# A change to a kernel

A Trainium2 kernel in raw Bass. Each change is traced through the code before it is run; then its result is given, and at the end why.

## The inputs

From the reference program:

~~~python
D_MODEL = 1024
BATCH = 1
SEQ = 256
DEPTH = 2
CONV_WIDTH = D_MODEL // 2
CONV_K = 3
N_HEADS = 8
QK_NOPE_DIM = 64
QK_ROPE_DIM = 32
V_HEAD_DIM = 64
QK_HEAD_DIM = QK_NOPE_DIM + QK_ROPE_DIM
Q_LORA_RANK = 256
KV_LORA_RANK = 128
ROPE_THETA = 10000.0
Q_BLOCK = 128
N_BRANCHES = 2
IN_COLS = 3 * CONV_WIDTH + Q_LORA_RANK + KV_LORA_RANK + QK_ROPE_DIM + N_BRANCHES * D_MODEL
N_EXPERTS = 16
N_GROUPS = 4
EXPERTS_PER_GROUP = N_EXPERTS // N_GROUPS
TOP_K = 2
D_EXPERT = 256
D_SHARED = 256
EPS = 1e-6
kernel_name = "hybrid_conv_mla_grouped_moe_adaln_encoder"
_drawn_inputs = setup_inputs
def setup_inputs(seed: int = 0) -> dict:
    key = jax.random.key(seed)
    ks = jax.random.split(key, 32)
    f32 = jnp.float32
    def nrm(k, shape, fan_in, mult=1.0):
        return jax.random.normal(k, shape, f32) * (mult * fan_in ** -0.5)
    def gain(k, shape):
        return 1.0 + 0.02 * jax.random.normal(k, shape, f32)
    x = jax.random.normal(ks[0], (BATCH, SEQ, D_MODEL), f32)
    c = jax.random.normal(ks[1], (BATCH, D_MODEL), f32)
    offset = jax.random.randint(ks[2], (BATCH, 1), 0, SEQ, dtype=jnp.int32)
    positions = jnp.broadcast_to(jnp.arange(SEQ, dtype=jnp.int32)[None, :], (BATCH, SEQ)) + offset
    L = DEPTH
    return {
        'x': x,
        'c': c,
        'positions': positions,
        'w_ada': nrm(ks[3], (L, D_MODEL, 6 * D_MODEL), D_MODEL, 0.5),
        'b_ada': 0.01 * jax.random.normal(ks[4], (L, 6 * D_MODEL), f32),
        'g_mix': gain(ks[5], (L, D_MODEL)),
        'g_ffn': gain(ks[6], (L, D_MODEL)),
        'w_in': nrm(ks[7], (L, D_MODEL, IN_COLS), D_MODEL),
        'conv_w': nrm(ks[8], (L, CONV_K, CONV_WIDTH), CONV_K),
        'g_q_a': gain(ks[9], (L, Q_LORA_RANK)),
        'w_uq': nrm(ks[10], (L, Q_LORA_RANK, N_HEADS * QK_HEAD_DIM), Q_LORA_RANK),
        'g_kv_a': gain(ks[11], (L, KV_LORA_RANK)),
        'w_ukv': nrm(ks[12], (L, KV_LORA_RANK, N_HEADS * (QK_NOPE_DIM + V_HEAD_DIM)), KV_LORA_RANK),
        'g_qn': gain(ks[13], (L, QK_HEAD_DIM)),
        'g_kn': gain(ks[14], (L, QK_HEAD_DIM)),
        'w_conv_out': nrm(ks[15], (L, CONV_WIDTH, D_MODEL), CONV_WIDTH),
        'w_attn_out': nrm(ks[16], (L, N_HEADS * V_HEAD_DIM, D_MODEL), N_HEADS * V_HEAD_DIM),
        'w_o': nrm(ks[17], (L, D_MODEL, D_MODEL), D_MODEL),
        'w_router': nrm(ks[18], (D_MODEL, N_EXPERTS), D_MODEL),
        'b_router': 0.01 * jax.random.normal(ks[19], (N_EXPERTS,), f32),
        'w_e_gate': nrm(ks[20], (L, N_EXPERTS, D_MODEL, D_EXPERT), D_MODEL),
        'w_e_up': nrm(ks[21], (L, N_EXPERTS, D_MODEL, D_EXPERT), D_MODEL),
        'w_e_down': nrm(ks[22], (L, N_EXPERTS, D_EXPERT, D_MODEL), D_EXPERT),
        'w_s_gate': nrm(ks[23], (L, D_MODEL, D_SHARED), D_MODEL),
        'w_s_up': nrm(ks[24], (L, D_MODEL, D_SHARED), D_MODEL),
        'w_s_down': nrm(ks[25], (L, D_SHARED, D_MODEL), D_SHARED),
    }
def setup_inputs(seed=0):
    import zlib
    import numpy as np
    out = dict(_drawn_inputs(seed))
    spreads = {}
    factors = {'g_q_a': 8.0, 'g_kv_a': 5.121, 'g_qn': 8.0, 'g_kn': 8.0}
    for name, (base, spread) in spreads.items():
        noise = np.random.default_rng([zlib.crc32(name.encode()), seed]).standard_normal(out[name].shape)
        drawn = base * np.exp(spread * noise) if base else spread * noise
        out[name] = __import__('jax').numpy.asarray(drawn.astype(out[name].dtype))
    for name, factor in factors.items():
        out[name] = (out[name] * factor).astype(out[name].dtype)
    return out
~~~

## The kernel

This version passes the check below. Parts that the changes do not touch are left out, as marked.

~~~python
from contextlib import ExitStack
import numpy as np
import concourse.bass as bass
from concourse import mybir
from concourse.alu_op_type import AluOpType as ALU
ACT = mybir.ActivationFunctionType
AX = mybir.AxisListType
F32 = mybir.dt.float32
BF16 = mybir.dt.bfloat16
I32 = mybir.dt.int32
P = 128
EPS = 1e-6
ROPE_THETA = 10000.0
BANK = 512
SLOTS = 64
CHUNK = 4096
RING = 5
class Signal:
    def __init__(self, sem, per_layer=1):
        self.sem, self.per_layer = sem, per_layer
    def __call__(self, layer, n=1):
        return self.sem, layer * self.per_layer + n
def trunk(nc, x, c, positions, w_ada, b_ada, g_mix, g_ffn, w_in, conv_w, g_q_a, w_uq, g_kv_a, w_ukv,
          g_qn, g_kn, w_conv_out, w_attn_out, w_o, w_router, b_router, w_e_gate, w_e_up, w_e_down,
          w_s_gate, w_s_up, w_s_down, out):
    _, S, D = x.shape
    L = w_in.shape[0]
    CW = w_conv_out.shape[1]
    QR, KR = w_uq.shape[1], w_ukv.shape[1]
    E, F = w_e_gate.shape[1], w_e_gate.shape[3]
    DH = g_qn.shape[1]
    NH = w_uq.shape[2] // DH
# ... lines 33 to 39 left out
    C = D // P
    NB = CW // P
    LAT = QR + KR + RD
    QB = QR // P
    PAIRS = E // 2
    GROUPS = S // SLOTS
    EXTRAS = 8
    assert 2 * S // SLOTS <= EXTRAS
    ITERS = EXTRAS // 2
    SCALE = DH ** -0.5
    FC = F // P
    UNITS = 22
# ... lines 52 to 55 left out
    o_ga = o_lat + LAT
    o_gb = o_ga + D
    with ExitStack() as ctx:
# ... lines 59 to 62 left out
        ring = sb("ring", [P, RING, CHUNK])
# ... lines 64 to 106 left out
        extra_expert = sb("extra_expert", [P, EXTRAS], I32)
# ... lines 108 to 124 left out
        qk = part(5128, T, 2, NH, DH)
# ... lines 126 to 128 left out
        qkT = part(10760, 2, 2, S)
# ... lines 130 to 149 left out
        s_act = part(16896, FC, S)
        aT = part(17408, FC, P)
# ... lines 152 to 165 left out
        psum = ctx.enter_context(nc.psum_tensor("psum", [P, 8, BANK], F32))
        slot_loaded = [signal(f"slot{i}_loaded") for i in range(RING)]
# ... lines 168 to 186 left out
        mod_ready = signal("mod_columns_ready")
# ... lines 188 to 205 left out
        unit_psum = signal("unit_in_psum", UNITS)
# ... lines 207 to 212 left out
        gb_tanh = signal("gate_b_tanh", 4)
        qkT_psum = signal("qk_turned", NH)
        qkT_ready = signal("qkT_ready", NH)
# ... lines 216 to 247 left out
        gu_psum = signal("gate_up_in_psum", PAIRS)
        tanh_ready = signal("expert_tanh_ready", PAIRS)
        act_ready = signal("expert_act_ready", PAIRS)
        aT_psum = signal("expert_act_turned", PAIRS)
        aT_ready = signal("aT_ready", PAIRS)
        down_psum = signal("down_in_psum", 2 * PAIRS)
        y_act = signal("y_by_scalar", PAIRS)
        y_dve = signal("y_by_vector", PAIRS)
        added_psum = signal("added_to_tokens", PAIRS)
        moe_psum = signal("moe_out_in_psum")
        moe_added = signal("moe_added", 1)
        extras_ready = signal("extras_listed")
        x_loaded_w = signal("extra_weights_loaded")
# ... lines 261 to 275 left out
        x_free = signal("extra_pass_done")
        chunks, number = [], {}
# ... lines 278 to 304 stand in the diff
                chunk((f"wo{i}", l), [(0, C, w_o[l, :, i * BANK:(i + 1) * BANK].rearrange("(c p) n -> p c n", p=P))],
                      mix_psum(l, 2 + 2 * i))
            if l + 1 < L:
# ... lines 308 to 320 stand in the diff
            n = number[key]
            return slot_loaded[n % RING].sem, 16 * len(pieces_before(n))
        def pieces_before(n):
            return [q for i in range(n % RING, n + 1, RING) for q in chunks[i][0]]
        PRM = {}
        at = 0
        for l in range(L):
            for name, n in (("g_mix", C), ("g_ffn", C), ("g_q_a", QB), ("g_kv_a", 1), ("conv", 3 * NB)):
                PRM[name, l] = at
                at += n
        PRM["c"] = at
        NROWS = at + C
# ... lines 333 to 335 left out
        sh_of = lambda l, which: mod_cols[:, l % 2, 0, 0:C] if which == 0 else mod_cols[:, l % 2, 1, C:2 * C]
        block = ctx.enter_context(nc.Block())
# ... lines 338 to 366 stand in the diff
                    dst = ring[:, n % RING, :].rearrange("p (k n) -> p k n", k=k)[:, :, a:a + width]
                    sp.dma_start(dst, src).then_inc(slot_loaded[n % RING].sem, 16)
                for l in range(L):
                    if n == number["cc", l]:
                        if l:
                            sp.wait_ge(*up_psum(l - 1, 2 * T))
                        sp.dma_start(uq_sb, w_uq[l].rearrange("(c p) n -> p c n", p=P)).then_inc(latw_loaded.sem, 16)
                        sp.dma_start(ukv_sb, w_ukv[l]).then_inc(latw_loaded.sem, 16)
                    if n == number["shared", l]:
                        if l:
# ... lines 377 to 384 stand in the diff
        @block.gpsimd
        def _(gp):
# ... lines 387 to 407 left out
            def gates(l, which):
                gp.wait_ge(*ada_row_ready(0, 3 * l + 2 + which))
                if l:
                    gp.wait_ge(*(mix_added if which == 0 else moe_added)(l - 1))
                first = 0 if which == 0 else 2
                for j in range(2):
                    q = 32 * (first + j)
                    ins = gp.partition_broadcast(gate_rows[:, which, j * BANK:(j + 1) * BANK], ada_row[q:q + 1, :], P)
                    if j == 0:
                        link(ins)
                ins.then_inc(gate_ready.sem, 1)
# ... lines 419 to 431 stand in the diff
        def _(act):
            for l in range(L):
# ... lines 434 to 450 left out
            def load_bias(s):
                if s >= 2:
                    act.wait_ge(*ada_row_ready(0, s - 1))
                for j in range(4):
                    a = ((s % 3) * 4 + j) * BANK
                    act.dma_start(ada_bias[32 * j:32 * j + 32, s % 2, :],
                                  b_ada[s // 3, a:a + BANK].partition_broadcast(32)) \
                        .then_inc(bias_loaded[s % 2].sem, 16)
            def mod_columns(s, bank):
                act.wait_ge(*ada_turned(0, s + 1))
                src = psum[:, bank, :].rearrange("p (b j r) -> p j b r", b=4, r=32)[:, :, :, 0]
                nc.scalar.activation(mod_cols[:, (s // 3) % 2, s % 3, :].rearrange("p (j b) -> p j b", b=4), src,
                                     ACT.Identity).then_inc(mod_ready.sem, 1)
                if s + 2 < 3 * L:
                    load_bias(s + 2)
            def square_x(l, which):
                if which:
                    act.wait_ge(*mix_added(l))
                elif l:
# ... lines 470 to 493 left out
            mod_columns(0, 7)
            for l in range(L):
# ... lines 496 to 503 stand in the diff
                                         accum_out=sumsq[:, t, 0:1])
                    nc.scalar.activation(unused[:, t, QR:], psum[:, 2 + t, QR:QR + KR], ACT.Square,
                                         accum_out=sumsq[:, t, 1:2]).then_inc(lat_squares.sem, 1)
                def copy_cc(j):
                    act.wait_ge(*unit_psum(l, 2 * j + 1))
# ... lines 509 to 518 left out
                for n, (t, what, bank) in enumerate(((0, "q", 2), (0, "kv", 4), (1, "q", 6), (1, "kv", 2))):
                    act.wait_ge(*up_psum(l, n + 1))
                    if what == "q":
                        flat = qk[:, t, 0].rearrange("p h d -> p (h d)")
                        nc.scalar.activation(flat[:, 0:BANK], psum[:, bank, :], ACT.Identity)
                        nc.scalar.activation(flat[:, BANK:], psum[:, bank + 1, 0:NH * DH - BANK], ACT.Identity) \
                            .then_inc(qkv_copied.sem, 1)
                    else:
                        src = psum[:, bank:bank + 2, :].rearrange("p b (h d) -> p (b h) d", d=ND + VD)
                        nc.scalar.activation(qk[:, t, 1, :, 0:ND], src[:, :, 0:ND], ACT.Identity)
                        nc.scalar.activation(v_sb[:, t, :, :], src[:, :, ND:], ACT.Identity) \
                            .then_inc(qkv_copied.sem, 1)
                def square_qk(t):
# ... lines 532 to 535 left out
                    nc.scalar.activation(sq[:, :, :], qk[:, t].rearrange("p a h d -> p (a h) d"), ACT.Square) \
                        .then_inc(qk_squares.sem, 1)
                def copy_ya(j):
                    act.wait_ge(*unit_psum(l, 7 + j))
                    nc.scalar.activation(merged[:, 2 * j:2 * j + 2, :].rearrange("p c s -> p (c s)"),
                                         psum[:, j % 2, :], ACT.Identity, scale=0.5).then_inc(ya_ready.sem, 1)
                def tanh_unit(n):
                    act.wait_ge(*unit_psum(l, n + 1))
# ... lines 544 to 549 left out
                    else:
                        j = n - 14
                        nc.scalar.activation(tanh_b[:, 2 * j:2 * j + 2, :].rearrange("p c s -> p (c s)"),
                                             psum[:, n % 2, :], ACT.Tanh, scale=0.5).then_inc(gb_tanh.sem, 1)
# ... lines 554 to 558 left out
                copy_ya(3)
                tanh_unit(10)
                def copy_qkT(h):
# ... lines 562 to 568 stand in the diff
                    if h + 1 < NH:
                        copy_qkT(h + 1)
                    act.wait_ge(*bias_ready(l, h + 1))
# ... lines 572 to 574 left out
                        ins = nc.scalar.activation(probs[:, h % 2, t, :], psum[:, 4 + h % 2, t * S:(t + 1) * S], ACT.Exp,
                                                   bias=bias_m[:, h % 2, t:t + 1], scale=SCALE,
                                                   accum_out=denom[:, h % 2, t:t + 1])
# ... lines 578 to 591 stand in the diff
                    mod_columns(3 * l + 3, 7)
                act.wait_ge(*router_psum(l))
                nc.scalar.activation(router_out[0:E, :], psum[0:E, 5, 0:S], ACT.Identity).then_inc(router_copied.sem, 1)
# ... lines 595 to 600 left out
                for n in range(0, 2 * C, 2):
                    half, q = divmod(n, C)
# ... lines 603 to 610 left out
                def copy_y(i):
                    act.wait_ge(*down_psum(l, 2 * i + 1))
                    nc.scalar.activation(y[:, 0:BANK], psum[:, 7, :], ACT.Identity).then_inc(y_act.sem, 1)
                for i in range(PAIRS + 1):
                    if i < PAIRS:
                        act.wait_ge(*gu_psum(l, i + 1))
                        nc.scalar.activation(e_tanh[:, i % 2, :], psum[:, 4 + i % 2, 0:F], ACT.Tanh, scale=0.5) \
                            .then_inc(tanh_ready.sem, 1)
                    if i >= 1:
                        act.wait_ge(*aT_psum(l, i))
                        nc.scalar.activation(aT.rearrange("p c s -> p (c s)"), psum[:, 6, 0:FC * P], ACT.Identity) \
# ... lines 622 to 624 left out
                listed = act.value_load(n_extras[0:1, 0:1], min_val=0, max_val=EXTRAS)
                before = act.value_load(passes_before[0:1, 0:1], min_val=0, max_val=L * ITERS)
                with act.Fori(0, ITERS) as j:
                    with act.If(listed > 2 * j):
# ... lines 629 to 638 left out
                        nc.scalar.activation(e_tanh[:, 0, :], psum[:, 7, 0:F], ACT.Tanh, scale=0.5) \
                            .then_inc(x_tanh.sem, 1)
                        act.wait_ge(x_aT_psum.sem, j + before + 1)
                        nc.scalar.activation(aT.rearrange("p c s -> p (c s)"), psum[:, 6, 0:FC * P],
                                             ACT.Identity).then_inc(x_aT.sem, 1)
                        act.wait_ge(x_down.sem, j + before + 1)
                        nc.scalar.activation(y[:, 0:BANK], psum[:, 4, :], ACT.Identity).then_inc(x_y_act.sem, 1)
        @block.vector
        def _(ve):
# ... lines 648 to 675 left out
            turn = 1.5 * 2.0 ** 23
# ... lines 677 to 682 left out
            link(nc.vector.tensor_scalar(angle[:, 2], angle[:, 1], turn, None, ALU.add))
            link(nc.vector.tensor_scalar(angle[:, 1], angle[:, 2], -turn, None, ALU.add))
# ... lines 685 to 691 left out
            def mean_squares(l, n, outs):
                for k, (dst, src, width) in enumerate(outs):
                    ins = nc.vector.tensor_scalar(dst, src, 1.0 / width, EPS, ALU.mult, ALU.add)
# ... lines 695 to 702 left out
            def add_bias(s, bank):
                ve.wait_ge(*ada_sums(0, 4 * s + 4))
                ve.wait_ge(bias_loaded[s % 2].sem, 64 * (s // 2 + 1))
                if s:
                    ve.wait_ge(*ada_turned(0, s))
                    if s % 3 == 0:
                        ve.wait_ge(*gate_ready(s // 3 - 1, 2))
                    elif s % 3 == 2:
                        ve.wait_ge(*gate_ready(s // 3, 1))
                nc.vector.tensor_tensor(ada_row[:, :], psum[:, bank, :], ada_bias[:, s % 2, :], ALU.add) \
                    .then_inc(ada_row_ready.sem, 1)
            def gains(s):
                l, k = divmod(s, 3)
                ve.wait_ge(*mod_ready(0, s + 1))
# ... lines 717 to 730 left out
            norm_x(0, 0)
            add_bias(0, 7)
            gains(0)
# ... lines 734 to 740 stand in the diff
                for t in range(T):
                    nc.vector.tensor_scalar(lat_n[:, t, 0:QR], psum[:, 2 + t, 0:QR], rstd[:, t:t + 1], None, ALU.mult)
                    nc.vector.tensor_scalar(lat_n[:, t, QR:], psum[:, 2 + t, QR:QR + KR], rstd[:, T + t:T + t + 1],
                                            None, ALU.mult)
                    nc.vector.tensor_copy(qk[:, t, 1, :, ND:],
# ... lines 746 to 749 left out
                for j in range(2):
                    ve.wait_ge(*cc_ready(l, j + 1))
                    ve.wait_ge(*unit_psum(l, 2 * j + 2))
# ... lines 753 to 766 left out
                for j in range(2):
                    ve.wait_ge(*unit_psum(l, 5 + j))
                    nc.vector.tensor_tensor(yc[:, 2 * j:2 * j + 2, :], psum[:, j, :].rearrange("p (c s) -> p c s", c=2),
                                            yc[:, 2 * j:2 * j + 2, :], ALU.mult).then_inc(conv_ready.sem, 1)
                for t in range(T):
                    ve.wait_ge(*qk_squares(l, t + 1))
                    link(nc.vector.tensor_reduce(rstd[:, :], sq[:, :, :], AX.X, ALU.add))
                    mean_squares(l, 3 + t, [(mean_sq[:, :], rstd[:, :], DH)])
                    flat = qk[:, t].rearrange("p a h d -> p (a h) d")
                    link(nc.vector.tensor_tensor(flat, flat, rstd[:, :].unsqueeze(2).broadcast_to([P, 2 * NH, DH]),
                                                 ALU.mult))
                    for a in range(2):
                        ins = nc.vector.tensor_tensor(qk[:, t, a], qk[:, t, a],
                                                      head_gain[:, l, a, :].unsqueeze(1).broadcast_to([P, NH, DH]),
# ... lines 781 to 787 left out
                    for dst, a, b in ((tmp[0], x1, cos), (tmp[1], x2, sin), (tmp[2], x2, cos), (tmp[3], x1, sin)):
                        ins = nc.vector.tensor_tensor(dst, a, b, ALU.mult)
# ... lines 790 to 802 left out
                for h in range(NH):
# ... lines 804 to 811 left out
                        ins = nc.vector.tensor_scalar(probs[:, h % 2, t, :], probs[:, h % 2, t, :],
                                                      denom[:, h % 2, t:t + 1], None, ALU.mult)
# ... lines 814 to 824 stand in the diff
                    ve.wait_ge(*unit_psum(l, 19 + j))
                    ve.wait_ge(*gb_tanh(l, j + 1))
                    nc.vector.scalar_tensor_tensor(out=cc_tmp[:, j % 2, :],
# ... lines 828 to 834 left out
                def add_gated(which, sig, order, done):
                    ve.wait_ge(*gate_ready(l, which + 1))
                    for n, (t, half) in enumerate(order):
# ... lines 838 to 840 left out
                        xs = x_sb[:, t, half * BANK:(half + 1) * BANK]
                        link(nc.vector.tensor_tensor(tmp, psum[:, 2 * t + half, :],
                                                     gate_rows[:, which, half * BANK:(half + 1) * BANK], ALU.mult))
# ... lines 844 to 847 left out
                if l + 1 < L:
                    add_bias(3 * l + 3, 7)
                modulate_half(l, 1)
                if l + 1 < L:
# ... lines 852 to 911 left out
                for n in range(1, 2 * C, 2):
                    half, q = divmod(n, C)
# ... lines 914 to 921 left out
                def list_extras():
# ... lines 923 to 950 left out
                    nc.vector.tensor_copy(extra_expert[:, :], expert_f)
                    for src, dst in ((slot_of, slot_x), (combine, combine_x)):
                        for t in range(T):
# ... lines 954 to 956 left out
                            link(nc.vector.tensor_reduce(dst[:, t, :], scratch_e, AX.X, ALU.add))
# ... lines 958 to 967 left out
                for i in range(PAIRS + 1):
                    if i == 2:
                        list_extras()
                    if i < PAIRS:
                        ve.wait_ge(*tanh_ready(l, i + 1))
                        a = e_act[:, i % 2, :]
                        link(nc.vector.scalar_tensor_tensor(out=a, in0=e_tanh[:, i % 2, :], scalar=1.0,
                                                            in1=psum[:, 4 + i % 2, 0:F], op0=ALU.add, op1=ALU.mult))
                        nc.vector.scalar_tensor_tensor(out=a, in0=a, scalar=0.5, in1=psum[:, 4 + i % 2, F:2 * F],
                                                       op0=ALU.mult, op1=ALU.mult).then_inc(act_ready.sem, 1)
                    if i >= 1:
                        ve.wait_ge(*down_psum(l, 2 * i))
                        nc.vector.tensor_copy(y[:, BANK:], psum[:, 6, :]).then_inc(y_dve.sem, 1)
                ve.wait_ge(*extras_ready(l))
                listed = ve.value_load(n_extras[0:1, 0:1], min_val=0, max_val=EXTRAS)
                before = ve.value_load(passes_before[0:1, 0:1], min_val=0, max_val=L * ITERS)
                with ve.Fori(0, ITERS) as j:
                    with ve.If(listed > 2 * j):
                        for t in range(T):
                            for k in range(2):
                                ins = nc.vector.tensor_scalar(onehot_x[:, t, k, :], slot_id[:, :],
                                                              slot_x[:, t, bass.ds(2 * j + k, 1)], None, ALU.is_equal)
                        ins.then_inc(x_onehot.sem, 1)
                        ve.wait_ge(x_onehot.sem, j + before + 1)
                        for t in range(T):
                            for k in range(2):
                                ins = nc.vector.tensor_scalar(weighted_x[:, t, k, :], onehot_x[:, t, k, :],
                                                              combine_x[:, t, bass.ds(2 * j + k, 1)], None, ALU.mult)
# ... lines 996 to 1004 left out
                        nc.vector.scalar_tensor_tensor(out=e_act[:, 0, :], in0=e_tanh[:, 0, :], scalar=1.0,
                                                       in1=psum[:, 7, 0:F], op0=ALU.add, op1=ALU.mult) \
                            .then_inc(x_act1.sem, 1)
                        ve.wait_ge(x_act1.sem, j + before + 1)
                        nc.vector.scalar_tensor_tensor(out=e_act[:, 0, :], in0=e_act[:, 0, :], scalar=0.5,
                                                       in1=psum[:, 7, F:2 * F], op0=ALU.mult, op1=ALU.mult) \
                            .then_inc(x_act.sem, 1)
                        ve.wait_ge(x_down.sem, j + before + 1)
                        nc.vector.tensor_copy(y[:, BANK:], psum[:, 5, :]).then_inc(x_y_dve.sem, 1)
                ve.wait_ge(*moe_psum(l))
                add_gated(1, moe_psum, [(t, h) for t in range(T) for h in range(2)], moe_added)
        @block.tensor
# ... lines 1017 to 1024 stand in the diff
                        q = 2 * i + k
                        for j in range(4):
                            ins = nc.tensor.matmul(psum[32 * j:32 * j + 32, bank, :], c_act[:, q, :],
                                                   w[:, k, j * BANK:(j + 1) * BANK], start=q == 0, stop=q == C - 1)
                    ins.then_inc(ada_sums.sem, 1)
            def ada_turn(s, bank):
                pe.wait_ge(*ada_row_ready(0, s + 1))
                for b in range(4):
                    ins = turn(psum[:, bank, b * P:(b + 1) * P], ada_row[:, b * P:(b + 1) * P])
                ins.then_inc(ada_turned.sem, 1)
            def turn_x(l, which):
                pe.wait_ge(*xn_ready(l, which + 1))
                for b in range(4):
                    for k in range(2):
                        for t in range(T):
                            q = 2 * b + k
                            ins = turn(psum[:, 3 + b, k * S + t * P:k * S + (t + 1) * P], xn[:, t, q * P:(q + 1) * P])
                    ins.then_inc(xnT_ready.sem, 1)
            def unit(l, n, w, src, k, a):
# ... lines 1044 to 1050 left out
                ins.then_inc(unit_psum.sem, 1)
            def bank_emptied(l, n):
# ... lines 1053 to 1063 left out
                if p < 18:
                    return gb_tanh(l, p - 13)
                return yb_gated(l, p - 17)
            pe.wait_ge(*consts(0, 6))
            pe.wait_ge(params_loaded.sem, 16 * (7 * L + 3 + T))
            turn(psum[:, 6, 0:NROWS], rows[0:NROWS, :]).then_inc(cols_psum.sem, 1)
            pe.wait_ge(*c_ready(0))
# ... lines 1071 to 1082 stand in the diff
                w = slot(("lat", l), C)
                for t in range(T):
                    for q in range(C):
# ... lines 1086 to 1093 left out
                for t in range(T):
                    pe.wait_ge(*lat_ready(l, t + 1))
                    for b in range(QB + 1):
                        ins = turn(psum[:, 4 + t, b * P:(b + 1) * P], lat_n[:, t, b * P:(b + 1) * P])
# ... lines 1098 to 1100 left out
                def up_q(t, bank):
                    for a, n in ((0, BANK), (BANK, NH * DH - BANK)):
                        for q in range(QB):
                            ins = nc.tensor.matmul(psum[:, bank + a // BANK, 0:n], latT[:, q, t * P:(t + 1) * P],
                                                   uq_sb[:, q, a:a + n], start=q == 0, stop=q == QB - 1)
                    ins.then_inc(up_psum.sem, 1)
                def up_kv(t, bank):
                    for a in range(2):
                        ins = nc.tensor.matmul(psum[:, bank + a, :], latT[:, QB, t * P:(t + 1) * P],
                                               ukv_sb[:, a * BANK:(a + 1) * BANK], start=True, stop=True)
# ... lines 1111 to 1118 stand in the diff
                conv_unit(4, "cb", 0)
                pe.wait_ge(*qkv_copied(l, 1))
                up_kv(1, 2)
# ... lines 1122 to 1125 left out
                    unit(l, 6 + j, slot(("conv", l), NB), yc, NB, j * S)
                def gate_unit(n):
                    key = ("ga%d" if n < 14 else "gb%d") % ((n - 10) % 4 // 2)
# ... lines 1129 to 1139 stand in the diff
                    if h:
                        pe.wait_ge(*pT_ready(l, h))
                    for k in range(T):
                        for t in range(T):
                            ins = turn(psum[:, 6, k * S + t * P:k * S + (t + 1) * P],
# ... lines 1145 to 1159 left out
                for h in range(NH):
                    if h + 1 < NH:
                        turn_qk(h + 1)
                    pe.wait_ge(*qkT_ready(l, h + 1))
                    if h >= 2:
                        pe.wait_ge(*exp_done(l, h - 1))
                    for t in range(T):
                        ins = nc.tensor.matmul(psum[:, 4 + h % 2, t * S:(t + 1) * S],
                                               qkT[0:DH, h % 2, 0, t * P:(t + 1) * P], qkT[0:DH, h % 2, 1, :],
                                               start=True, stop=True)
# ... lines 1170 to 1192 stand in the diff
                pe.wait_ge(*mod_ready(0, 3 * l + 3))
                for half in range(2):
                    pe.wait_ge(*loaded((f"wo{half}", l)))
                    w = slot((f"wo{half}", l), C)
                    for t in range(T):
                        for q in range(C):
                            ins = nc.tensor.matmul(psum[:, 2 * t + half, :], merged[:, q, t * P:(t + 1) * P], w[:, q, :],
                                                   start=q == 0, stop=q == C - 1)
                        ins.then_inc(mix_psum.sem, 1)
                if l + 1 < L:
                    ada_products(3 * l + 3, 7)
                turn_x(l, 1)
                if l + 1 < L:
                    ada_turn(3 * l + 3, 7)
# ... lines 1207 to 1214 left out
                def shared_block(m, bank, sig=None):
                    for q in range(C):
                        ins = nc.tensor.matmul(psum[:, bank, (m % FC) * S:(m % FC + 1) * S], w[:, q, m * P:(m + 1) * P],
# ... lines 1218 to 1222 left out
                for t in range(T):
                    ins = turn(psum[:, 6, t * E:(t + 1) * E], router_out[0:E, t * P:(t + 1) * P])
# ... lines 1225 to 1228 left out
                if l + 1 < L:
                    pe.wait_ge(*mod_ready(0, 3 * l + 4))
# ... lines 1231 to 1239 left out
                for t in range(T):
                    for half in range(2):
                        for q in range(FC):
                            ins = nc.tensor.matmul(psum[:, 2 * t + half, :], s_act[:, q, t * P:(t + 1) * P],
                                                   sdown_sb[:, q, half * BANK:(half + 1) * BANK],
# ... lines 1245 to 1248 left out
                for n in range(2 * C):
                    half, q = divmod(n, C)
# ... lines 1251 to 1258 left out
                for b in range(4):
                    pe.wait_ge(*(hE_act if b % 2 == 0 else hE_dve)(l, (2 * C - 4 + b) // 2 + 1))
                    for k in range(2):
                        for t in range(T):
                            j = 2 * b + k
                            ins = turn(psum[:, 4 + b, k * S + t * P:k * S + (t + 1) * P],
                                       weighted[:, t, 2 * j:2 * j + 2, :].rearrange("p e s -> p (e s)"))
                    ins.then_inc(combT_psum.sem, 1)
                def gate_up(i):
                    pe.wait_ge(*loaded(("gu", l, 2 * i)))
                    pe.wait_ge(*loaded(("gu", l, 2 * i + 1)))
                    if i >= 2:
                        pe.wait_ge(*act_ready(l, i - 1))
                    elif i == 0:
                        pe.wait_ge(*combT_act(l, 2))
                        pe.wait_ge(*combT_dve(l, 2))
                    for q in range(C):
                        for k in range(2):
                            ins = nc.tensor.matmul(psum[k * SLOTS:(k + 1) * SLOTS, 4 + i % 2, :], hE[:, q, 2 * i + k, :],
                                                   slot(("gu", l, 2 * i + k), C)[:, q, :], start=q == 0,
                                                   stop=q == C - 1)
                    ins.then_inc(gu_psum.sem, 1)
                def turn_act(i):
# ... lines 1282 to 1284 left out
                    for q in range(FC):
                        ins = turn(psum[:, 6, q * P:(q + 1) * P], e_act[:, i % 2, q * P:(q + 1) * P])
                    ins.then_inc(aT_psum.sem, 1)
                def down(i):
                    pe.wait_ge(*loaded(("down", l, i)))
                    pe.wait_ge(*aT_ready(l, i + 1))
                    w = slot(("down", l, i), 2 * FC)
                    if i:
                        pe.wait_ge(*y_act(l, i))
                    for half in range(2):
                        for q in range(FC):
                            for k in range(2):
                                ins = nc.tensor.matmul(psum[k * SLOTS:(k + 1) * SLOTS, 7 - half, :],
                                                       aT[:, q, k * SLOTS:(k + 1) * SLOTS],
                                                       w[:, k * FC + q, half * BANK:(half + 1) * BANK],
                                                       start=q == 0, stop=q == FC - 1)
                        ins.then_inc(down_psum.sem, 1)
                def add_tokens(i):
                    pe.wait_ge(*y_act(l, i + 1))
                    pe.wait_ge(*y_dve(l, i + 1))
                    for t in range(T):
                        for half in range(2):
                            ins = nc.tensor.matmul(psum[:, 2 * t + half, :], combT[:, i, t * P:(t + 1) * P],
                                                   y[:, half * BANK:(half + 1) * BANK], start=False,
                                                   stop=i == PAIRS - 1)
                    ins.then_inc(added_psum.sem, 1)
                for i in range(PAIRS + 2):
                    if i < PAIRS:
                        gate_up(i)
                    if 1 <= i <= PAIRS:
# ... lines 1315 to 1317 left out
                    if 1 <= i <= PAIRS:
                        down(i - 1)
                if l == 0:
                    turn(psum[:, 7, 0:P], ident[:, :]).then_inc(x_free.sem, 1)
# ... lines 1322 to 1328 stand in the diff
                        for q in range(C):
                            for t in range(T):
                                ins = nc.tensor.matmul(psum[:, 4 + q % 2, (q // 2) * P:(q // 2 + 1) * P],
# ... lines 1332 to 1336 left out
                        for t in range(T):
                            ins = turn(psum[:, 6, t * P:(t + 1) * P], weighted_x[:, t].rearrange("p e s -> p (e s)"))
# ... lines 1339 to 1341 left out
                        pe.wait_ge(x_loaded_w.sem, j * F_LOADED + before * F_LOADED + F_LOADED)
                        for q in range(C):
                            for k in range(2):
                                w = ring[:, (first + k) % RING, :].rearrange("p (c n) -> p c n", c=C)
# ... lines 1346 to 1349 left out
                        for q in range(FC):
                            ins = turn(psum[:, 6, q * P:(q + 1) * P], e_act[:, 0, q * P:(q + 1) * P])
                        ins.then_inc(x_aT_psum.sem, 1)
                        pe.wait_ge(x_aT.sem, j + before + 1)
                        w = ring[:, (first + 2) % RING, :].rearrange("p (k n) -> p k n", k=2 * FC)
                        for half in range(2):
                            for q in range(FC):
                                for k in range(2):
                                    ins = nc.tensor.matmul(psum[k * SLOTS:(k + 1) * SLOTS, 4 + half, :],
                                                           aT[:, q, k * SLOTS:(k + 1) * SLOTS],
                                                           w[:, k * FC + q, half * BANK:(half + 1) * BANK],
                                                           start=q == 0, stop=q == FC - 1)
# ... lines 1362 to 1364 left out
                        for t in range(T):
                            for half in range(2):
                                ins = nc.tensor.matmul(psum[:, 2 * t + half, :], combT[:, 0, t * P:(t + 1) * P],
                                                       y[:, half * BANK:(half + 1) * BANK], start=False,
                                                       stop=True, skip_group_check=True)
                        ins.then_inc(x_free.sem, 1)
                turn(psum[:, 4, 0:P], ident[:, :]).then_inc(moe_psum.sem, 1)
_INS = ["x", "c", "positions", "w_ada", "b_ada", "g_mix", "g_ffn", "w_in", "conv_w", "g_q_a", "w_uq", "g_kv_a",
        "w_ukv", "g_qn", "g_kn", "w_conv_out", "w_attn_out", "w_o", "w_router", "b_router", "w_e_gate", "w_e_up",
        "w_e_down", "w_s_gate", "w_s_up", "w_s_down"]
# ... lines 1375 to 1388 left out
~~~

## The check

Each version is built for the chip and then run in the instruction-level simulator with its race detector on. The run must end, and the outputs must be finite and agree with the reference within bounds. A version can fail by a data race, a semaphore race, a deadlock, NaN or inf, wrong values, a read of memory that it has not written, or a refusal by the build. The simulator fills memory that was never written with NaN and refuses most reads of bytes that still belong to an earlier tile.

## Change 1, to the kernel above

~~~diff
--- before.py
+++ after.py
@@ -278,27 +278,26 @@
         def chunk(key, pieces, freed_by):
             number[key] = len(chunks)
             chunks.append((pieces, freed_by))
-        def ada_chunks(s):
+        def ada_chunks(s, parts=range(4)):
             w = w_ada[s // 3, :, (s % 3) * 4 * BANK:(s % 3 + 1) * 4 * BANK].rearrange("(c p) n -> p c n", p=P)
-            for i in range(4):
+            for i in parts:
                 chunk(("ada", s, i), [(0, 2, w[:, 2 * i:2 * i + 2, :])], ada_sums(0, 4 * s + i + 1))
         def in_chunk(l, key, a, n, freed_by):
             chunk((key, l), [(0, C, w_in[l, :, a:a + n].rearrange("(c p) n -> p c n", p=P))], freed_by)
         ada_chunks(0)
         for l in range(L):
-            if l:
-                ada_chunks(3 * l + 1)
             in_chunk(l, "lat", o_lat, LAT, lat_psum(l, T))
             in_chunk(l, "cc", o_cc, CW, unit_psum(l, 3))
             in_chunk(l, "cx", o_cx, CW, unit_psum(l, 4))
             in_chunk(l, "cb", o_cb, CW, unit_psum(l, 6))
             chunk(("conv", l), [(0, NB, w_conv_out[l].rearrange("(c p) n -> p c n", p=P))], unit_psum(l, 10))
-            for i in range(2):
-                in_chunk(l, f"ga{i}", o_ga + i * BANK, BANK, unit_psum(l, 12 + 2 * i))
-            for i in range(2):
-                in_chunk(l, f"gb{i}", o_gb + i * BANK, BANK, unit_psum(l, 16 + 2 * i))
-            if l == 0:
-                ada_chunks(1)
+            in_chunk(l, "ga0", o_ga, BANK, unit_psum(l, 12))
+            ada_chunks(3 * l + 1, [0])
+            in_chunk(l, "ga1", o_ga + BANK, BANK, unit_psum(l, 14))
+            ada_chunks(3 * l + 1, [1, 2])
+            in_chunk(l, "gb0", o_gb, BANK, unit_psum(l, 16))
+            ada_chunks(3 * l + 1, [3])
+            in_chunk(l, "gb1", o_gb + BANK, BANK, unit_psum(l, 18))
             ada_chunks(3 * l + 2)
             chunk(("attn", l), [(0, NB, w_attn_out[l].rearrange("(c p) n -> p c n", p=P))], unit_psum(l, UNITS))
             for i in range(2):
@@ -308,13 +307,16 @@
                 ada_chunks(3 * l + 3)
             chunk(("shared", l), [(0, C, w_s_gate[l].rearrange("(c p) n -> p c n", p=P)),
                                   (F, C, w_s_up[l].rearrange("(c p) n -> p c n", p=P))], s_up_psum(l))
-            for i in range(PAIRS):
-                for k in range(2):
-                    chunk(("gu", l, 2 * i + k),
-                          [(0, C, w_e_gate[l, 2 * i + k].rearrange("(c p) n -> p c n", p=P)),
-                           (F, C, w_e_up[l, 2 * i + k].rearrange("(c p) n -> p c n", p=P))], gu_psum(l, i + 1))
-                chunk(("down", l, i), [(0, 2 * FC, w_e_down[l, 2 * i:2 * i + 2].rearrange("e (c p) n -> p (e c) n", p=P))],
-                      down_psum(l, 2 * i + 2))
+            for i in range(PAIRS + 1):
+                for e in range(2 * i, min(2 * i + 2, E)):
+                    chunk(("gu", l, e), [(0, C, w_e_gate[l, e].rearrange("(c p) n -> p c n", p=P)),
+                                         (F, C, w_e_up[l, e].rearrange("(c p) n -> p c n", p=P))], gu_psum(l, i + 1))
+                if i:
+                    chunk(("down", l, i - 1),
+                          [(0, 2 * FC, w_e_down[l, 2 * i - 2:2 * i].rearrange("e (c p) n -> p (e c) n", p=P))],
+                          down_psum(l, 2 * i))
+            for k in range(3):
+                chunk(("extra", l, k), [], moe_psum(l))
         def slot(key, k):
             return ring[:, number[key] % RING, :].rearrange("p (k n) -> p k n", k=k)
         def loaded(key):
@@ -338,29 +340,39 @@
         @block.sync
         def _(sp):
             sp.dma_start(x_sb[:, :, :], x[0].rearrange("(t p) d -> p t d", p=P)).then_inc(x_loaded.sem, 16)
-            def load_extras(l, n):
+            def load_pair(l, j):
+                slots = [ring[:, number["extra", l, k] % RING, :] for k in range(3)]
+                for k in range(2):
+                    e = sp.value_load(extra_expert[0:1, bass.ds(2 * j + k, 1)], min_val=0, max_val=E - 1)
+                    dst = slots[k].rearrange("p (c n) -> p c n", c=C)
+                    for at, w in ((0, w_e_gate), (F, w_e_up)):
+                        sp.dma_start(dst[:, :, at:at + F], w[l, bass.ds(e, 1)].rearrange("e (c p) n -> p (e c) n", p=P)) \
+                            .then_inc(x_loaded_w.sem, 16)
+                    dst = slots[2].rearrange("p (k n) -> p k n", k=2 * FC)
+                    sp.dma_start(dst[:, k * FC:(k + 1) * FC, :],
+                                 w_e_down[l, bass.ds(e, 1)].rearrange("e (c p) n -> p (e c) n", p=P)) \
+                        .then_inc(x_loaded_w.sem, 16)
+            def load_first_extras(l):
+                for k in range(3):
+                    sp.wait_ge(*chunks[number["extra", l, k] - RING][1])
                 sp.wait_ge(*extras_ready(l))
-                for k in range(3):
-                    sp.wait_ge(*chunks[n + k - RING][1])
                 listed = sp.value_load(n_extras[0:1, 0:1], min_val=0, max_val=EXTRAS)
+                with sp.If(listed > 0):
+                    load_pair(l, 0)
+                return listed
+            def load_further_extras(l, listed):
                 before = sp.value_load(passes_before[0:1, 0:1], min_val=0, max_val=L * ITERS)
-                with sp.Fori(0, ITERS) as j:
+                with sp.Fori(1, ITERS) as j:
                     with sp.If(listed > 2 * j):
                         sp.wait_ge(x_free.sem, j + before + 1)
-                        for k in range(2):
-                            e = sp.value_load(extra_expert[0:1, bass.ds(2 * j + k, 1)], min_val=0, max_val=E - 1)
-                            dst = ring[:, (n + k) % RING, :].rearrange("p (c n) -> p c n", c=C)
-                            dst_down = ring[:, (n + 2) % RING, :].rearrange("p (k n) -> p k n", k=2 * FC)
-                            for at, w in ((0, w_e_gate), (F, w_e_up)):
-                                sp.dma_start(dst[:, :, at:at + F],
-                                             w[l, bass.ds(e, 1)].rearrange("e (c p) n -> p (e c) n", p=P)) \
-                                    .then_inc(x_loaded_w.sem, 16)
-                            sp.dma_start(dst_down[:, k * FC:(k + 1) * FC, :],
-                                         w_e_down[l, bass.ds(e, 1)].rearrange("e (c p) n -> p (e c) n", p=P)) \
-                                .then_inc(x_loaded_w.sem, 16)
-                sp.wait_ge(*moe_psum(l))
+                        load_pair(l, j)
             for n, (pieces, _) in enumerate(chunks):
-                if n >= RING:
+                for l in range(L):
+                    if n == number["extra", l, 0]:
+                        listed = load_first_extras(l)
+                    if n == number["extra", l, 2] + RING - 2:
+                        load_further_extras(l, listed)
+                if n >= RING and pieces:
                     sp.wait_ge(*chunks[n - RING][1])
                 for a, k, src in pieces:
                     width = src.shape[2]
@@ -377,8 +389,7 @@
                             sp.wait_ge(*s_down_psum(l - 1))
                         sp.dma_start(sdown_sb[:, :, :], w_s_down[l].rearrange("(c p) n -> p c n", p=P)) \
                             .then_inc(sdown_loaded.sem, 16)
-                    if n == number["down", l, PAIRS - 1]:
-                        load_extras(l, n + 1)
+            load_further_extras(L - 1, listed)
             sp.wait_ge(*moe_added(L - 1))
             sp.dma_start(out[0].rearrange("(t p) d -> p t d", p=P), x_sb[:, :, :]).then_inc(out_stored.sem, 16)
             sp.wait_ge(out_stored.sem, 16)
@@ -419,13 +430,10 @@
                 gp.wait_ge(*gate_ready(l, which + 1))
             for l in range(L):
                 power(l, 1, T)
-                if l:
-                    gates(l, 0)
                 power(l, 2, 2 * T)
                 power(l, 3, 2 * NH)
                 power(l, 4, 2 * NH)
-                if l == 0:
-                    gates(l, 0)
+                gates(l, 0)
                 gates(l, 1)
                 power(l, 5, T)
         @block.scalar
@@ -496,8 +504,6 @@
                 if l:
                     square_x(l, 0)
                 modulate_half(l, 0)
-                if l:
-                    mod_columns(3 * l + 1, 7)
                 for t in range(T):
                     act.wait_ge(*lat_psum(l, t + 1))
                     nc.scalar.activation(unused[:, t, 0:QR], psum[:, 2 + t, 0:QR], ACT.Square,
@@ -562,7 +568,7 @@
                     act.wait_ge(*qkT_psum(l, h + 1))
                     if h >= 2:
                         act.wait_ge(*scores_psum(l, h - 1))
-                    nc.scalar.activation(qkT[0:DH, h % 2].rearrange("p a s -> p (a s)"), psum[0:DH, 2 + h % 2, :],
+                    nc.scalar.activation(qkT[0:DH, h % 2].rearrange("p a s -> p (a s)"), psum[0:DH, 2, :],
                                          ACT.Identity).then_inc(qkT_ready.sem, 1)
                 copy_qkT(0)
                 for h in range(NH):
@@ -578,14 +584,14 @@
                     ins.then_inc(exp_done.sem, 1)
                     if h < 7:
                         tanh_unit(11 + h)
+                    if h == 4:
+                        mod_columns(3 * l + 1, 3)
                     act.wait_ge(*pT_psum(l, h + 1))
                     if h >= 2:
                         act.wait_ge(*pv_psum(l, h - 1))
                     nc.scalar.activation(probsT[:, h % 2].rearrange("p a s -> p (a s)"), psum[:, 6, :],
                                          ACT.Identity).then_inc(pT_ready.sem, 1)
-                if l == 0:
-                    mod_columns(1, 0)
-                mod_columns(3 * l + 2, 2)
+                mod_columns(3 * l + 2, 3)
                 square_x(l, 1)
                 modulate_half(l, 1)
                 if l + 1 < L:
@@ -734,7 +740,6 @@
             for l in range(L):
                 if l:
                     norm_x(l, 0)
-                    add_bias(3 * l + 1, 7)
                 modulate_half(l, 0)
                 ve.wait_ge(*lat_squares(l, T))
                 mean_squares(l, 2, [(mean_sq[:, 0:T], sumsq[:, :, 0], QR), (mean_sq[:, T:2 * T], sumsq[:, :, 1], KR)])
@@ -814,11 +819,11 @@
                     ins.then_inc(probs_ready.sem, 1)
                     if h < 3:
                         gate_a(1 + h)
+                    if h == 3:
+                        add_bias(3 * l + 1, 3)
                     if h >= 2 and h % 2 == 0:
                         copy_oT(h // 2 - 1)
-                if l == 0:
-                    add_bias(1, 0)
-                add_bias(3 * l + 2, 2)
+                add_bias(3 * l + 2, 3)
                 copy_oT(NH // 2 - 1)
                 gains(3 * l + 2)
                 for j in range(4):
@@ -1017,8 +1022,8 @@
         def _(pe):
             def turn(dst, src):
                 return nc.tensor.transpose(dst, src, ident[0:src.shape[0], 0:src.shape[0]])
-            def ada_products(s, bank):
-                for i in range(4):
+            def ada_products(s, bank, parts=range(4)):
+                for i in parts:
                     pe.wait_ge(*loaded(("ada", s, i)))
                     w = slot(("ada", s, i), 2)
                     for k in range(2):
@@ -1071,12 +1076,7 @@
             ada_products(0, 7)
             ada_turn(0, 7)
             for l in range(L):
-                if l:
-                    pe.wait_ge(*y_act(l - 1, PAIRS))
-                    ada_products(3 * l + 1, 7)
                 turn_x(l, 0)
-                if l:
-                    ada_turn(3 * l + 1, 7)
                 pe.wait_ge(*hT_act(l, 1))
                 pe.wait_ge(*hT_dve(l, 1))
                 pe.wait_ge(*loaded(("lat", l)))
@@ -1111,8 +1111,6 @@
                     ins.then_inc(up_psum.sem, 1)
                 pe.wait_ge(*latT_ready(l, T))
                 pe.wait_ge(latw_loaded.sem, 32 * (l + 1))
-                if l:
-                    pe.wait_ge(*mod_ready(0, 3 * l + 2))
                 up_q(0, 2)
                 up_kv(0, 4)
                 up_q(1, 6)
@@ -1129,11 +1127,11 @@
                     pe.wait_ge(*loaded((key, l)))
                     unit(l, n, slot((key, l), C), hT, C, (n % 2) * S)
                 def turn_qk(h):
-                    if h >= 2:
-                        pe.wait_ge(*qkT_ready(l, h - 1))
+                    if h:
+                        pe.wait_ge(*qkT_ready(l, h))
                     for a in range(2):
                         for t in range(T):
-                            ins = turn(psum[0:DH, 2 + h % 2, a * S + t * P:a * S + (t + 1) * P], qk[:, t, a, h, :])
+                            ins = turn(psum[0:DH, 2, a * S + t * P:a * S + (t + 1) * P], qk[:, t, a, h, :])
                     ins.then_inc(qkT_psum.sem, 1)
                 def turn_probs(h):
                     pe.wait_ge(*probs_ready(l, h + 1))
@@ -1170,23 +1168,21 @@
                     ins.then_inc(scores_psum.sem, 1)
                     if h < 7:
                         gate_unit(11 + h)
+                    if h < 4:
+                        ada_products(3 * l + 1, 3, [h])
+                    elif h == 4:
+                        ada_turn(3 * l + 1, 3)
                     else:
-                        if l == 0:
-                            pe.wait_ge(*gb_tanh(l, 3))
-                            ada_products(1, 0)
-                        pe.wait_ge(*qkT_ready(l, NH - 1))
-                        ada_products(3 * l + 2, 2)
-                        if l == 0:
-                            ada_turn(1, 0)
+                        if h == 5:
+                            pe.wait_ge(*mod_ready(0, 3 * l + 2))
+                        ada_products(3 * l + 2, 3, [h - 5] if h < 7 else [2, 3])
                     turn_probs(h)
                     if h:
                         apply_probs(h - 1)
-                ada_turn(3 * l + 2, 2)
+                ada_turn(3 * l + 2, 3)
                 apply_probs(NH - 1)
                 pe.wait_ge(*oT_ready(l, NH // 2))
                 pe.wait_ge(*loaded(("attn", l)))
-                if l == 0:
-                    pe.wait_ge(*mod_ready(0, 2))
                 for j in range(4):
                     unit(l, 18 + j, slot(("attn", l), NB), oT, NB, j * S)
                 pe.wait_ge(*merged_ready(l, 4))
@@ -1322,7 +1318,7 @@
                 pe.wait_ge(*extras_ready(l))
                 listed = pe.value_load(n_extras[0:1, 0:1], min_val=0, max_val=EXTRAS)
                 before = pe.value_load(passes_before[0:1, 0:1], min_val=0, max_val=L * ITERS)
-                first = number["down", l, PAIRS - 1] + 1
+                first = number["extra", l, 0]
                 with pe.Fori(0, ITERS) as j:
                     with pe.If(listed > 2 * j):
                         pe.wait_ge(x_onehot.sem, j + before + 1)
~~~

### Trace

1. Hunks in order.
- Chunk list: `ada_chunks` takes `parts`; the four chunks of s=3l+1 are interleaved with ga0/ga1/gb0/gb1; `down` i-1 now follows `gu` pair i; three empty `extra` chunks per layer, freed by `moe_psum(l)`.
- Sync: the extras load splits into `load_first_extras` and `load_further_extras`; ring waits only when `pieces`; `sp.wait_ge(*moe_psum(l))` removed.
- GpSimd: `gates(l, 0)` after `power(l, 4, ...)` for every layer.
- Scalar: `copy_qkT` reads bank 2 only; `mod_columns(3l+1, 3)` at h=4; `mod_columns(3l+2, 3)` after the loop.
- Vector: `add_bias(3l+1, 3)` at h=3; `add_bias(3l+2, 3)` after the loop.
- Tensor: ada work moves into the head loop on bank 3; `turn_qk` uses bank 2 and waits `qkT_ready(l, h)`; waits on `y_act(l-1, PAIRS)` and `mod_ready` removed; `first = number["extra", l, 0]`.

2. Chunk numbers, layer 0, RING=5. ada0 0-3, lat 4, cc 5, cx 6, cb 7, conv 8, ga0 9, ada(1,0) 10, ga1 11, ada(1,1) 12, ada(1,2) 13, gb0 14, ada(1,3) 15, gb1 16, ada(2,0..3) 17-20, attn 21, wo0 22, wo1 23, ada3 24-27, shared 28, gu0..gu3 29-32, down0 33, then gu pair i and down i-1, gu14 49, gu15 50, down6 51, down7 52, extra 53-55. Layer 1: lat 56, cc 57, cx 58, extra 101-103 (no ada chunks before shared), 104 chunks in all.

3. Can the ring deadlock in the head loop? Tensor consumes: unit 10 (9); h0 unit 11 (9), ada(1,0) 10; h1 unit 12 (11), 12; h2 unit 13 (11), 13; h3 unit 14 (14), 15; h4 unit 15 (14); h5 unit 16 (16), 17; h6 unit 17 (16), 18; h7 19, 20; then 21. Chunk n waits for n-5: 14 needs `unit_psum(l,12)` (unit 11, h0); 15 needs ada_sums 5 (h0); 16 needs count 14 (unit 13, h2); 17 ada_sums 6 (h1); 18 ada_sums 7 (h2); 19 count 16 (unit 15, h4); 20 ada_sums 8 (h3); 21 count 18 (h6). Every release comes before the first use of the waiting chunk. `ada_sums` still counts 4s+i+1 in order s=0,1,2,3,4,5.

4. Expert ring. Tensor order: gate_up0 (29,30), gate_up1 (31,32), down0 (33), gate_up2 (34,35), down1 (36). Chunk 34 waits for 29, `gu_psum(l,1)`; 36 for 31; 38 for 33, `down_psum(l,2)`, raised in trip 1 before gate_up3 in trip 3. At i=8 `range(16, 16)` is empty and only down7 is added. List order equals use order.

5. Extra slots. 53, 54, 55 map to slots 3, 4, 0, and Tensor reads `(first + k) % RING` and `(first + 2) % RING`, the same slots. `load_first_extras` waits for chunks 48 (down5, `down_psum(0,12)`), 49 and 50 (`gu_psum(0,8)`), which closes the overwrite. `loaded` counts pieces, so empty chunks add 0. Chunks 56, 57 take slots 1, 2 after down6 and down7 are released. At n = 55+3 = 58, `load_further_extras(0)` runs, then chunk 58 waits for chunk 53's `moe_psum(0)`; that replaces the removed wait. For layer 1, 103+3 = 106 is outside the list, so only the trailing call runs, with `listed` from layer 1.

6. Pair 0 lost its `x_free` wait. In layer 0 its slots are covered by step 5; in layer 1, slots 1, 2, 3 of chunks 101-103 wait on 96-98, all after `moe_psum(0)` in Tensor order. Pair j≥1 waits `x_free` ≥ j+before+1, meaning pass j-1 is finished, so one pair of six DMAs is in flight per `x_loaded_w` threshold. The first load of layer 1 follows `extras_ready(1)`, long after Tensor's last layer-0 wait.

7. Late read of `passes_before`. It is now read at n=58, after two more DMAs. Could Vector rewrite it first? Layer 1's `list_extras` needs gu chunks of layer 1, which Sync issues after n=58. The line that writes `passes_before` is left out. If listed>2, Tensor's trip 1 cannot finish until Sync has loaded; if not, the value is unused, but an update just after layer 0's extras loop would be unordered with this read. The printed Vector code shows no such update between the loop and `add_gated`.

8. Bank 2 for `turn_qk`. `turn_qk(h+1)` waits `qkT_ready(l, h+1)`, the Scalar copy of head h out of bank 2. Scalar's `copy_qkT(h+1)` waits `qkT_psum(l,h+2)` and `scores_psum(l,h)`, both issued by Tensor before it needs that copy. No cycle: in trip h, `turn_qk(h+1)` and the scores wait for copy h, not for copy h+1.

9. Bank 3, first write at h=0. Earlier users in the layer: `turn_x` (read by the hT copies, waited via `hT_act`, `hT_dve`), lat for t=1, the second part of `up_q(0, 2)` (read by the first qkv copy, waited via `qkv_copied(l, 1)`), and `up_kv(1, 2)` on banks 2-3, read by the fourth qkv copy on Scalar, both halves being one queue ahead of `copy_qkT(0)`. Tensor waits `qkT_ready(l,1)` before the scores of h=0, and `turn_qk(0)` reads `qk`, which follows `qkv_copied` through `qk_squares`; the wait at lines 1145-1159 is left out. Accumulation runs q=0..7 over h0-h3 with `start=q == 0`; the other loop work is on banks 0/1, 2, 4/5, 6; the banks in `apply_probs` are left out, and bank 3 held `turn_qk` before.

10. s=3l+1 chain. Vector `add_bias` at h=3 waits ada_sums 4s+4, raised in Tensor's trip 3 before `turn_probs(3)`; `probs_ready(l,4)` was raised already. It also waits `ada_turned(0,s)` and bias loaded by `mod_columns(s-2)`; s=1's bias load is in left-out lines. `ada_turn` at h=4 waits `ada_row_ready(0,s+1)`, so the bank 3 read is done. Scalar `mod_columns` at h=4 waits `ada_turned(0,s+1)`, raised before `turn_probs(4)`. Its `load_bias(s+2)` waits `ada_row_ready(0,s+1)`, already met. Tensor h=5 waits `mod_ready(0, 3l+2)`, count s+1, before restarting bank 3.

11. s=3l+2. `add_bias` waits `gate_ready(l,1)`; `gates(l,0)` needs `ada_row_ready(0,3l+2)` (h=3) and follows `power(l,4)`, needed earlier by Vector. `mod_columns(3l+2,3)` gives `mod_ready` 3l+3, which Tensor waits before wo writes banks 0-3. For l=1, `gates(1,0)` waits `mix_added(0)`.

12. Removed waits. `y_act(l-1, PAIRS)` guarded bank 7; `add_tokens(7)` waits the same count. `mod_ready(0,3l+2)` before `up_q(1,6)` guarded bank 7, no longer used by s=3l+1. `mod_ready(0,2)` guarded bank 0 and is implied by h=5. `mod_cols[.., 1]` is read by `modulate_half(l,1)`, after h=4. `gains(3l+2)` waits `mod_ready` 3l+3.

13. Weighing. No printed line shows a cycle, an unordered access or a miscount. The riskiest new access is the restart of bank 3 at h=5, closed by `pe.wait_ge(*mod_ready(0, 3 * l + 2))`; next are the late `passes_before` read and the register `listed` held across chunks. The version should pass.

Verdict before the run: it passes the check (chance of passing: 70 in 100).

### Result

The version passed the check.

## Why change 1 passed

A near version deadlocked:

~~~text
DeadlockException: Deadlock detected!
simulate(): machine quiescent with 24 timeline(s) still parked — deadlock:
  Core 0: DVE waits for PE, PE waits for DVE.
  The program has branches, so an instruction said to be still to come may never run.
  Core 0: DVE is stuck at I-1458 (EventSemaphore, just before kernel.py:716): ada_sums (Sem122) is 5 and must be >= 12. PE I-2965 (Matmult, kernel.py:1030) would add 1, but c
~~~

From that version to this one (the hunks that bear on the fault; 4 others are left out):

~~~diff
--- before.py
+++ after.py
@@ -583,4 +585,6 @@
                     if h < 7:
                         tanh_unit(11 + h)
+                    if h == 4:
+                        mod_columns(3 * l + 1, 3)
                     act.wait_ge(*pT_psum(l, h + 1))
                     if h >= 2:
@@ -588,7 +592,5 @@
                     nc.scalar.activation(probsT[:, h % 2].rearrange("p a s -> p (a s)"), psum[:, 6, :],
                                          ACT.Identity).then_inc(pT_ready.sem, 1)
-                    if h == 12:
-                        mod_columns(3 * l + 1, 0)
-                mod_columns(3 * l + 2, 1)
+                mod_columns(3 * l + 2, 3)
                 square_x(l, 1)
                 modulate_half(l, 1)
@@ -818,9 +820,9 @@
                     if h < 3:
                         gate_a(1 + h)
-                    if h == 11:
-                        add_bias(3 * l + 1, 0)
+                    if h == 3:
+                        add_bias(3 * l + 1, 3)
                     if h >= 2 and h % 2 == 0:
                         copy_oT(h // 2 - 1)
-                add_bias(3 * l + 2, 1)
+                add_bias(3 * l + 2, 3)
                 copy_oT(NH // 2 - 1)
                 gains(3 * l + 2)
@@ -1167,24 +1169,23 @@
                     if h < 7:
                         gate_unit(11 + h)
+                    if h < 4:
+                        ada_products(3 * l + 1, 3, [h])
+                    elif h == 4:
+                        ada_turn(3 * l + 1, 3)
                     else:
-                        k, part_no = divmod(h - 7, 4)
-                        if k < 2:
-                            if part_no == 0:
-                                pe.wait_ge(*gb_tanh(l, 3 + k))
-                            ada_products(3 * l + 1 + k, k, [part_no])
+                        if h == 5:
+                            pe.wait_ge(*mod_ready(0, 3 * l + 2))
+                        ada_products(3 * l + 2, 3, [h - 5] if h < 7 else [2, 3])
                     turn_probs(h)
-                    if h == 12:
-                        ada_turn(3 * l + 1, 0)
                     if h:
                         apply_probs(h - 1)
-                ada_turn(3 * l + 2, 1)
+                ada_turn(3 * l + 2, 3)
                 apply_probs(NH - 1)
                 pe.wait_ge(*oT_ready(l, NH // 2))
                 pe.wait_ge(*loaded(("attn", l)))
                 for j in range(4):
-                    if j < 2:
-                        pe.wait_ge(*mod_ready(0, 3 * l + 2 + j))
                     unit(l, 18 + j, slot(("attn", l), NB), oT, NB, j * S)
                 pe.wait_ge(*merged_ready(l, 4))
+                pe.wait_ge(*mod_ready(0, 3 * l + 3))
                 for half in range(2):
                     pe.wait_ge(*loaded((f"wo{half}", l)))
~~~

The most fragile place is the ada chain moved into the head loop, where three engines count one sequence. The rule comes from the code: `add_bias(s, bank)` waits `ada_sums(0, 4 * s + 4)`, so Tensor must issue all four parts of the two s placed inside `range(NH)`, 3l+1 and 3l+2, with NH = 8, without first needing anything that Vector does after that wait.

This version does. `ada_products(3 * l + 1, 3, [h])` for h = 0 to 3 takes `ada_sums` from 4 to 8 in layer 0. `[h - 5] if h < 7 else [2, 3]` adds parts 0, 1, 2, 3 and reaches 12. `add_bias` stands at `h == 3`, `ada_turn` and `mod_columns` at `h == 4`, all trips that exist.

The near version used `divmod(h - 7, 4)` and tests for `h == 11` and `h == 12`, which eight heads never reach. Only h = 7 issued one part, so `ada_sums` stopped at 4 + 1 = 5. Vector's `add_bias(3 * l + 2, 1)` needed 12, as the message says: "is 5 and must be >= 12". Tensor was likely held in `ada_turn(3 * l + 2, 1)`, waiting on `ada_row_ready`; the message names only "PE waits for DVE". Neither version is shown on a chip (not run).

The trace in hindsight. Steps 3 and 10 decided it: they put the ada parts on trips h = 0 to 7 and found `ada_sums` counting in order, the count the near version broke. One count in step 7 is false: by n = 58 Sync has issued four more DMAs, not two, because `uq_sb` and `ukv_sb` are also loaded at `number["cc", l]`, which is 57; the step's argument does not depend on it. Step 7 rested on the unprinted write of `passes_before`; step 9 on the unprinted wait before `turn_qk(0)` and the banks of `apply_probs`; step 10 on the first bias load of s = 1. The pass settles these for this simulator run, and shows the build accepts `listed` held across chunks; how many extra trips ran is not shown. Step 13 ranked the h = 5 restart first; no run tests that wait's removal (not run).

To carry over. When counted work moves into a static loop under tests such as `h == 4`, check each test against the loop's real range, then add up the semaphore increments issued before the producer blocks and compare the total with the value the consumer waits for.
